# A change to a kernel

A Trainium2 kernel in raw Bass. Each change is traced through the code before it is run; then its result is given, and at the end why.

## The inputs

From the reference program:

~~~python
D_MODEL = 1024
BATCH = 1
SEQ = 512
DEPTH = 2
CTX_LEN = 256
GRID_W = 64
D_MIX = D_MODEL
W_ATTN = D_MIX // 4
W_FOURIER = D_MIX // 4
W_CONV = D_MIX // 4
W_POOL = D_MIX // 4
HEAD_DIM = 64
N_Q_HEADS = W_ATTN // HEAD_DIM
N_KV_HEADS = 2
Q_PER_KV = N_Q_HEADS // N_KV_HEADS
N_FOURIER_HEADS = 4
FOURIER_HEAD_DIM = W_FOURIER // N_FOURIER_HEADS
CONV_WIDTH = 31
POOL_WINDOWS = (2, 4, 8, 16)
POOL_GROUP = W_POOL // len(POOL_WINDOWS)
D_FF = -(-(8 * D_MODEL) // (3 * 256)) * 256
ROPE_THETA = 10000.0
Q_BLOCK = 128
EPS = 1e-6
ATTN_SCALE = HEAD_DIM ** -0.5
OFF_Q = 0
OFF_K = OFF_Q + N_Q_HEADS * HEAD_DIM
OFF_V = OFF_K + N_KV_HEADS * HEAD_DIM
OFF_F = OFF_V + N_KV_HEADS * HEAD_DIM
OFF_C = OFF_F + W_FOURIER
OFF_P = OFF_C + 2 * W_CONV
D_IN = OFF_P + W_POOL
RET_HEADS = 8
RET_DK = 64
RET_DV = 128
RET_CHUNK = 128
CONV_W = 1024
CONV_K = 3
MLA_HEADS = 8
MLA_NOPE = 128
MLA_ROPE = 64
MLA_DV = 128
Q_LORA = 384
KV_LORA = 256
ATTN_BLOCK = 128
ROPE_BASE = 10000.0
def setup_inputs(seed=0):
    out = dict(first_inputs(seed))
    for name, value in second_inputs(seed + 1).items():
        if name != "x":
            out[name + "_2"] = value
    return out
def setup_inputs(seed=0):
    import zlib
    import numpy as np
    out = dict(_drawn_inputs(seed))
    spreads = {}
    factors = {'g_norm1': 3.294,
     'q_norm_g': 8.0,
     'k_norm_g': 8.0,
     'conv_dw_b': 4.54,
     'conv_ln_g': 6.771,
     'conv_ln_b': 6.039,
     'pool_scale': 5.072,
     'post_norm_2': 3.716,
     'even_conv_b_2': 30.727,
     'ret_gn_2': 6.412,
     'q_a_norm_2': 8.0,
     'kv_a_norm_2': 4.925}
    for name, (base, spread) in spreads.items():
        noise = np.random.default_rng([zlib.crc32(name.encode()), seed]).standard_normal(out[name].shape)
        drawn = base * np.exp(spread * noise) if base else spread * noise
        out[name] = __import__('jax').numpy.asarray(drawn.astype(out[name].dtype))
    for name, factor in factors.items():
        out[name] = (out[name] * factor).astype(out[name].dtype)
    return out
~~~

## The kernel

This version passes the check below. Parts that the changes do not touch are left out, as marked.

~~~python
from contextlib import ExitStack
import numpy as np
import concourse.bass as bass
from concourse import mybir
F32 = mybir.dt.float32
F32R = mybir.dt.float32r
I32 = mybir.dt.int32
ALU = mybir.AluOpType
ACT = mybir.ActivationFunctionType
AX = mybir.AxisListType
P = 128
NX, NC = 512, 256
NT = NX + NC
DC = 8
FH = 11
EPS = 1e-6
RAW = 4
# ... lines 18 to 21 left out
SEGS = [(0, NX), (NX, NC)]
# ... lines 23 to 28 left out
        self.name, self.kc, self.n, self.j0, self.at = name, kc, n, j0, at
# ... lines 30 to 44 left out
GEMMS = plan()
GEMM = {g.name: g for g in GEMMS}
# ... lines 47 to 81 left out
def wait(eng, sem, value):
    if isinstance(value, int) and value <= 0:
        return
    eng.wait_ge(sem, value)
def build_program(nc, d):
    stack = ExitStack()
    with stack:
# ... lines 89 to 92 left out
        def sb(name, width, dt=F32):
# ... lines 94 to 97 left out
        X = Xf[:, :].rearrange("p (c t) -> p c t", c=DC)
# ... lines 99 to 114 left out
        def pa(name):
            a, w = PAR[name]
            return par[:, a:a + w]
# ... lines 118 to 140 left out
        W = [sb(f"work{s}", NT) for s in range(8)]
# ... lines 142 to 149 left out
        fsilu, fh = sb("ffn_silu", NT), sb("ffn_h", NT)
        endB = top[0]
        phase()
        QK = sb("ret_qk", 8 * NX)[:, :].rearrange("p (c t) -> p c t", c=8)
        VE = sb("ret_v", 4 * 1024)[:, :].rearrange("p (b f) -> p b f", b=4)
# ... lines 155 to 157 left out
        Y = at("layer_y", 8 * NX, F32, region + 16 * NX * 4)[:, :].rearrange("p (c t) -> p c t", c=8)
# ... lines 159 to 173 left out
        LAT = at("latent", 5 * NX, F32, region + 8 * NX * 4)[:, :].rearrange("p (c t) -> p c t", c=5)
        WL = [at(f"work_latent{s}", NX, F32, region + s * NX * 4) for s in range(8)]
        WY = [at(f"work_out{s}", NX, F32, region + (8 + s) * NX * 4) for s in range(8)]
        Y2 = at("layer_y2", 8 * NX, F32, region)[:, :].rearrange("p (c t) -> p c t", c=8)
# ... lines 178 to 181 left out
        G = [ps("prod0", 1024), ps("prod1", 1024)]
        M0, M1, MM = ps("misc0", 1024), ps("misc1", 512), ps("misc2", 512)
        SUMS = 1000
        def sem(name):
            return stack.enter_context(nc.semaphore(name))
        raw_landed = [sem(f"raw_landed{s}") for s in range(RAW)]
        hi_ready, lo_ready = sem("hi_ready"), sem("lo_ready")
        panel_done = sem("panel_done")
        bank_free = [sem("bank_free0"), sem("bank_free1")]
        mod_step, afac_ready, c_ready, c_landed = sem("mod_step"), sem("afac_ready"), sem("c_ready"), sem("c_landed")
        half_landed = [sem("half_landed0"), sem("half_landed1")]
# ... lines 193 to 198 stand in the diff
        conv_tick, dve_step, act_step = sem("conv_tick"), sem("dve_step"), sem("act_step")
        ft_ready, ft_copied, dft_landed, dft_used, fy_copied = (
            sem("ft_ready"), sem("ft_copied"), [sem("dft_landed0"), sem("dft_landed1")], sem("dft_used"), sem("fy_copied"))
        mp_ready, rb_ready, turned, turn_copied = sem("mp_ready"), sem("rb_ready"), sem("turned"), sem("turn_copied")
        qk_normed, rot_ready, rope_done = sem("qk_normed"), sem("rot_ready"), sem("rope_done")
        scores_ready, negmax_ready, exp_done = sem("scores_ready"), sem("negmax_ready"), sem("exp_done")
        probs_ready, probsT_ready, probsT_copied, pv_done = (
            sem("probs_ready"), sem("probsT_ready"), sem("probsT_copied"), sem("pv_done"))
        gated = sem("gated")
        ln_sum, ln_centered, ln_scaled, ln_act, pool_ready = (
            sem("ln_sum"), sem("ln_centered"), sem("ln_scaled"), sem("ln_act"), sem("pool_ready"))
        h_hi, h_lo = sem("h_hi"), sem("h_lo")
        decay_landed, ret_scores, ret_masked, ret_pv, ret_copied, ret_normed = (
            [sem("decay_landed0"), sem("decay_landed1")], sem("ret_scores"), sem("ret_masked"), sem("ret_pv"), sem("ret_copied"), sem("ret_normed"))
        ce_tick, trig = sem("ce_tick"), sem("trig")
# ... lines 214 to 227 left out
        def freed(eng, j):
            wait(eng, bank_free[j % 2], j // 2 + 1)
        def last(name):
            return GEMM[name].j0 + GEMM[name].n - 1
# ... lines 232 to 251 left out
        def _(sp):
# ... lines 253 to 261 left out
            def panels(name, first=0, stop=None):
                g = GEMM[name]
                def body(i, u):
# ... lines 265 to 272 left out
                    else:
                        wait(sp, lo_ready, j - RAW + 1)
# ... lines 275 to 278 left out
            sp.dma_start(X[:, :, :], d["xt"]).then_inc(x_landed, 16)
# ... lines 280 to 291 left out
            for c in range(DC):
                sp.wait_ge(resid_ready, DC + c + 1)
                sp.dma_start(d["out"][:, c, :], X[:, c, 0:NX]).then_inc(out_landed, 16)
            sp.wait_ge(out_landed, 16 * DC)
        @block.gpsimd
        def _(pool):
            for g in GEMMS:
# ... lines 299 to 301 left out
                    pool.wait_ge(hi_ready, j + 1)
                    nc.gpsimd.tensor_tensor(wlo[b][:, 0:w], raw[slot][:, 0:w], whi[b][:, 0:w].bitcast(F32),
                                            ALU.subtract).then_inc(lo_ready, 1)
# ... lines 305 to 311 stand in the diff
                def body(i, u):
                    j, b, used, _, _ = where(g, i, u)
                    p = 4 * i + u
                    pe.wait_ge(lo_ready, j + 1)
                    wait(pe, bank_free[b], used)
                    first = isinstance(p, int) and p == 0
                    tw = width(p) if callable(width) else width
                    segs = [s for s in SEGS if s[0] < tw]
                    for k in range(g.kc):
                        if first:
                            wait(pe, operand_lo, ready - g.kc + k + 1)
                        for q, (w, a) in enumerate(((whi, xh(k)), (whi, xl(k)), (wlo, xh(k)))):
                            for t0, tn in segs:
                                mm = pe.matmul(G[b][:, t0:t0 + tn], w[b][:, k * P:(k + 1) * P], a[:, t0:t0 + tn],
                                               start=(k == 0 and q == 0), stop=(k == g.kc - 1 and q == 2))
                    mm.then_inc(panel_done, 1)
# ... lines 328 to 343 stand in the diff
                    n["sq"] += 1
                pe.wait_ge(rs_ready, n["inst"] + 1)
                r = sq_tiles[2 + n["inst"] % 2]
                for tb in range(nb):
                    mm = pe.transpose(M0[:, tb * P:(tb + 1) * P], r[:, tb * P:(tb + 1) * P], ident)
                mm.then_inc(rb_ready, 1)
                n["inst"] += 1
            def turn(src, nb, free):
                free()
                half = 512 * (n["turn"] % 2) if nb == 4 else 0
                for tb in range(nb):
                    mm = pe.transpose(M0[:, half + tb * P:half + (tb + 1) * P], src[:, tb * P:(tb + 1) * P], ident)
                mm.then_inc(turned, 1)
                n["turn"] += 1
            def small_product(weights, source, segs, kc, m):
                wait(pe, operand_lo, n["op"])
                for k in range(kc):
                    for s, (t0, tn) in enumerate(segs):
                        mm = pe.matmul(M0[:, t0:t0 + tn], weights(k, m), source(k, s), start=(k == 0), stop=(k == kc - 1))
                mm.then_inc(mp_ready, 1)
                n["op"] += 1
            def rotate(chunk, perm):
                wait(pe, rope_done, n["rope"])
# ... lines 367 to 369 left out
            def attention(units, score, value, out, keys_tiles, ops_free):
                ends = head_ends(units)
                base = n["unit"]
                def scores(i):
# ... lines 374 to 376 left out
                    mm.then_inc(scores_ready, 1)
                def turn(i):
                    pe.wait_ge(probs_ready, base + i + 1)
                    wait(pe, probsT_copied, base + i)
                    for kb in range(units[i][3] // P):
                        mm = pe.transpose(M0[:, kb * P:(kb + 1) * P], keys_tiles[0][i % 2][:, kb * P:(kb + 1) * P], ident)
                    mm.then_inc(probsT_ready, 1)
                def weigh(i):
# ... lines 385 to 387 left out
                    if first:
                        done = sum(1 for e in ends if e < i)
                        wait(pe, operand_lo, n["op"] + done - ops_free + 1)
                    o = out(h, q0)
                    for kb in range(nk // P):
                        mm = pe.matmul(o, value(h, k0 // P + kb), keys_tiles[1][i % 2][:, kb * P:(kb + 1) * P],
                                       start=(kb == 0), stop=(kb == nk // P - 1))
                    mm.then_inc(pv_done, 1)
                scores(0)
                for i in range(len(units)):
                    if i + 1 < len(units):
                        scores(i + 1)
                    turn(i)
# ... lines 401 to 403 left out
                n["unit"] += len(units)
                n["op"] += len(ends)
# ... lines 406 to 412 stand in the diff
                freed(pe, g.j0 + 7)
                pe.wait_ge(small_landed, 16 * (l + 1))
                freed(pe, g.j0 + 12)
                turn(W[5], NT // P, lambda: None)
                pe.wait_ge(turn_copied, n["turn"])
                nb = width // P
                fb = 6 * l
                for tb in range(nb):
                    wait(pe, ft_copied, fb + tb - 1)
                    for c in range(2):
                        mm = pe.matmul(M0[:, 512 * (tb % 2) + 256 * c:512 * (tb % 2) + 256 * c + 256],
                                       PR[:, c, tb * P:(tb + 1) * P], dftd, start=True, stop=True)
                    mm.then_inc(ft_ready, 1)
                freed(pe, g.j0 + g.n - 1)
                freed(pe, g.j0 + g.n - 2)
                for tb in range(nb):
                    pe.wait_ge(ft_copied, fb + tb + 1)
                    pe.wait_ge(dft_landed[tb % 2], 16 * ((fb + tb) // 2 + 1))
                    t0, tn = SEGS[tb // 4]
                    lastb = tb == 3 or tb == 5
                    for c in range(2):
                        for q in range(2):
                            mm = pe.matmul(G[c][:, t0:t0 + tn], ftok[:, tb * 512 + c * 256 + q * P:tb * 512 + c * 256 + (q + 1) * P],
                                           dft[tb % 2][:, q * tn:(q + 1) * tn], start=(tb in (0, 4) and q == 0),
                                           stop=(lastb and q == 1))
                    mm.then_inc(dft_used, 1)
# ... lines 439 to 442 left out
                wait(pe, operand_lo, n["op"])
# ... lines 444 to 448 left out
                pe.wait_ge(rope_done, n["rope"])
# ... lines 450 to 460 left out
                wait(pe, operand_lo, n["op"])
                pe.wait_ge(conv_tick, CONV * (2 * len(segs)) + (CONV * 4 if l else 0))
                for c in range(2):
                    for t0, tn in segs:
                        mm = pe.matmul(M0[:, t0:t0 + tn], ones, acc[:, c, t0:t0 + tn], start=(c == 0), stop=(c == 1))
                mm.then_inc(ln_sum, 1)
                rms(2, width, W)
                pe.wait_ge(ln_act, 2 * (l + 1))
                for m in range(2):
                    small_product(lambda k, m: wpw[:, k, m * P:(m + 1) * P], lambda k, s: acc[:, k, segs[s][0]:segs[s][0] + segs[s][1]],
                                  segs, 2, m)
                pe.wait_ge(pool_ready, 2 * (l + 1))
# ... lines 473 to 485 stand in the diff
                freed(pe, j)
                turn((vfD if name == "ov" else vfE)[j % 2], NX // P, lambda: wait(pe, turn_copied, n["turn"] - 1))
            def ev_after(p):
                if p >= 1:
                    turn_value("ev", GEMM["ev"].j0 + p - 1)
                rotate(QK[:, p, :], co("perm2"))
            big("ev", xh, xl, NX, ready=n["op"], after=ev_after)
            turn_value("ev", last("ev"))
            pe.wait_ge(turn_copied, n["turn"])
            pe.wait_ge(rope_done, n["rope"])
            def ret_score(h):
                part = slice(64 * (h % 2), 64 * (h % 2) + 64)
                wait(pe, ret_masked, h - 1)
                for jb, c0, cn in RET_AT:
                    o = G[h % 2][:, c0:c0 + cn] if c0 < 1024 else M0[:, 512 * (h % 2):512 * (h % 2) + cn]
                    mm = pe.matmul(o, QK[part, 4 + h // 2, jb * P:(jb + 1) * P], QK[part, h // 2, jb * P:NX],
                                   start=True, stop=True)
                mm.then_inc(ret_scores, 1)
            ret_score(0)
            for h in range(8):
# ... lines 506 to 508 left out
                wait(pe, ret_copied, h - 1)
                o = (M1, MM)[h % 2]
                for q, (jb, c0, cn) in enumerate(RET_AT):
                    mm = pe.matmul(o[:, jb * P:NX], VE[:, jb, h * P:(h + 1) * P], scT[h % 2][:, c0:c0 + cn],
                                   start=(q == 0), stop=(q == 3))
                mm.then_inc(ret_pv, 1)
            for h in range(8):
                rms(1, NX, W, free=lambda: wait(pe, ret_normed, h))
            big("eg", xh, xl, NX, ready=n["op"])
            n["op"] += 8
            big("eout0", lambda k: MH[:, k, :], lambda k: ML[:, k, :], NX, ready=n["op"])
# ... lines 520 to 527 stand in the diff
            rms(3, NX, WL)
            rms(2, NX, WL, free=lambda: pe.wait_ge(t_ready, 8 * DC + 3))
            n["op"] += 5
            rotate(kr[:, 0:NX], co("perm2"))
            big("oq", xh, xl, NX, ready=n["op"] - 2)
            for c in range(4):
                freed(pe, GEMM["oq"].j0 + 8 + c)
                rotate(QR[:, 2 * c:2 * c + 2, :], co("perm2"))
            big("ok", lambda k: XH[:, 3 + k, :], lambda k: XL[:, 3 + k, :], NX, ready=n["op"])
            big("ov", lambda k: XH[:, 3 + k, :], lambda k: XL[:, 3 + k, :], NX, ready=n["op"],
                after=lambda p: turn_value("ov", GEMM["ov"].j0 + p - 1) if p else None)
            turn_value("ov", last("ov"))
            pe.wait_ge(turn_copied, n["turn"])
            pe.wait_ge(rope_done, n["rope"])
            def score2(unit, o):
                h, q0, _, nk = unit
                part = slice(64 * (h % 2), 64 * (h % 2) + 64)
                yield pe.matmul(o[:, 0:nk], QN[:, h, q0:q0 + P], KN[:, h, 0:nk], start=True, stop=False)
                piece = QR[part, 2 * (h // 2) + q0 // 256, q0 % 256:q0 % 256 + P]
                yield pe.matmul(o[:, 0:nk], piece, kr[part, 0:nk], start=False, stop=True)
# ... lines 548 to 557 stand in the diff
                    return
                w = KC_OF[j_static] * P
                act.wait_ge(raw_landed[j_static % RAW], 16 * (rnd + 1))
                nc.scalar.activation(whi[j_static % 2][:, 0:w], raw[j_static % RAW][:, 0:w], ACT.Copy).then_inc(hi_ready, 1)
            def stage(name, evac=None, after=None):
                g = GEMM[name]
                def body(i, u):
                    j, b, _, _, _ = where(g, i, u)
                    act.wait_ge(panel_done, j + 1)
                    if evac is not None:
                        evac(i, u, G[b], bank_free[b])
                    js = g.j0 + u + (4 * i if isinstance(i, int) else 4)
                    high(js + 2, (g.j0 + u + 2) // RAW + i + ring_shift(js + 2))
                    if after is not None:
                        after(i, u)
                each_panel(act, g, body)
            def rms(sources, width, Wt, ready):
                for c, src in enumerate(sources):
                    ready(c)
# ... lines 577 to 582 stand in the diff
                k, a = heads * width // P, 12 * (n["inst"] % 2)
                nc.scalar.activation(rootT[:, a:a + k], M0[:, SUMS:SUMS + k], ACT.Sqrt, bias=eps,
                                     scale=1.0 / dim).then_inc(sd_ready, 1)
                n["inst"] += 1
            def high_operand(dst, src, scale=None):
                if scale is None:
                    nc.scalar.activation(dst, src, ACT.Copy).then_inc(operand_hi, 1)
# ... lines 590 to 597 stand in the diff
                    n["t"] += 1
                    for s, (t0, tn) in enumerate([s for s in SEGS if s[0] < width]):
                        m = 2 * ((24 if which else 0) + c) + s
                        ins = nc.scalar.activation(XH[:, c, t0:t0 + tn], W[4 + c % 4][:, t0:t0 + tn], ACT.Identity,
# ... lines 602 to 609 stand in the diff
                    n["t"] += 1
                    high_operand(XH[:, dst + c, 0:NX], Wt[6 + c % 2][:, 0:NX])
            def mix_out(dst, width, scale=None):
                act.wait_ge(mp_ready, n["mp"] + 1)
                n["mp"] += 1
                high_operand(dst[:, 0:width], M0[:, 0:width], scale)
            def attention(units, scale, tiles, finish):
                ends = head_ends(units)
                base = n["unit"]
                def exps(i):
                    nk = units[i][3]
                    act.wait_ge(negmax_ready, base + i + 1)
                    wait(act, probsT_ready, base + i - 1 if i >= 2 else base)
# ... lines 623 to 625 left out
                def copies(i):
                    nk = units[i][3]
                    act.wait_ge(probsT_ready, base + i + 1)
                    wait(act, pv_done, base + i - 1 if i >= 2 else base)
                    nc.scalar.activation(tiles[1][i % 2][:, 0:nk], M0[:, 0:nk], ACT.Copy).then_inc(probsT_copied, 1)
# ... lines 631 to 642 left out
                n["unit"] += len(units)
# ... lines 644 to 646 left out
            high(0, ring_shift(0))
            high(1, ring_shift(0))
            act.wait_ge(x_landed, 16)
# ... lines 650 to 660 stand in the diff
                def win_out(i, u, src, free, l=l, segs=segs):
                    p = 4 * i + u
                    tw = win_width(l, p)
                    if p in (0, 2):
                        if p == 2:
                            freed(act, GEMM[f"win{l}"].j0 + 1)
# ... lines 667 to 676 left out
                    ins.then_inc(free, 1)
                stage(f"win{l}", win_out)
                n["turn"] += 1
                act.wait_ge(turned, n["turn"])
                nc.scalar.activation(vtok[:, 0:NT], M0[:, 0:NT], ACT.Copy).then_inc(turn_copied, 1)
                nb, fb = width // P, 6 * l
                for tb in range(2):
                    act.dma_start(dft[tb][:, 0:1024], d["dftx"][tb]).then_inc(dft_landed[tb % 2], 16)
                for tb in range(nb):
                    act.wait_ge(ft_ready, fb + tb + 1)
                    nc.scalar.activation(ftok[:, tb * 512:(tb + 1) * 512], M0[:, 512 * (tb % 2):512 * (tb % 2) + 512],
                                         ACT.Copy).then_inc(ft_copied, 1)
                for tb in range(2, nb):
                    act.wait_ge(dft_used, fb + tb - 1)
                    if tb < 4:
                        act.dma_start(dft[tb % 2][:, 0:1024], d["dftx"][tb]).then_inc(dft_landed[tb % 2], 16)
                    else:
                        act.dma_start(dft[tb % 2][:, 0:512], d["dftc"][tb - 4]).then_inc(dft_landed[tb % 2], 16)
# ... lines 695 to 710 left out
                for c in range(2):
                    act.wait_ge(ln_scaled, 2 * l + c + 1)
                    nc.scalar.activation(acc[:, c, 0:width], acc[:, c, 0:width], ACT.Silu, scale=pa(f"lng{l}")[:, c:c + 1],
                                         bias=pa(f"lnb{l}")[:, c:c + 1]).then_inc(ln_act, 1)
                for m in range(2):
# ... lines 716 to 723 stand in the diff
                        if u % 2 == 0:
                            wait(act, bank_free[(g.j0 + u - 1) % 2], (g.j0 + u - 1) // 2 + 2 * i + 1)
                            nc.scalar.activation(fsilu[:, 0:width], src[:, 0:width], ACT.Silu).then_inc(free, 1)
                    def hidden(i, u, g=g):
                        if u % 2:
                            _, b, used, _, _ = where(g, i, u)
                            act.wait_ge(bank_free[b], used + 1)
                            nc.scalar.activation(HH[:, 2 * i + u // 2, 0:width], fh[:, 0:width], ACT.Copy).then_inc(h_hi, 1)
                    def mod_load(i, u, base, count):
                        if isinstance(i, int) and 4 * i + u >= count:
                            return
                        wait(act, mod_step, 4 * (MOD_ALL + base + 4 * i + u))
                        for q in range(2):
                            act.dma_start(mod_half[q][:, :], d["wmod"][MOD_ALL + base + 4 * i + u, :, q * NX:(q + 1) * NX]
                                          ).then_inc(half_landed[q], 16)
                    def hidden_and_mod(i, u, hidden=hidden, half=half):
                        if l == 0:
# ... lines 741 to 752 stand in the diff
            stage("eqk", lambda i, u, src, free: nc.scalar.activation(QK[:, 4 * i + u, :], src[:, 0:NX], ACT.Copy).then_inc(free, 1))
            for h in range(2):
                act.dma_start(decay[h][:, :], d["decay"][h]).then_inc(decay_landed[h], 16)
            def value_stage(name, tiles, dst):
                def out(i, u, src, free):
                    nc.scalar.activation(tiles[(GEMM[name].j0 + u) % 2][:, 0:NX], src[:, 0:NX], ACT.Copy).then_inc(free, 1)
                def by_token(p):
                    act.wait_ge(turned, n["turn"] + 1)
# ... lines 761 to 773 left out
            for h in range(8):
                rms([RT[:, h, :]], NX, W, lambda _: act.wait_ge(ret_copied, 8))
                root(NX, 128)
            def eg_out(i, u, src, free):
                wait(act, t_ready, n["t"] - 1)
                nc.scalar.activation(W[4 + u % 2][:, 0:NX], src[:, 0:NX], ACT.Silu).then_inc(free, 1)
# ... lines 780 to 786 left out
            def ce_out(i, u, src, free):
                if u == 3:
                    wait(act, t_ready, t0 + i)
                    nc.scalar.activation(ce_s[:, 0:NX], src[:, 0:NX], ACT.Silu).then_inc(free, 1)
            def ce_high(i, u):
                if u == 3:
                    act.wait_ge(t_ready, t0 + i + 1)
                    nc.scalar.activation(MH[:, i, :], ce_z[:, 0:NX], ACT.Copy).then_inc(operand_hi, 1)
# ... lines 795 to 811 stand in the diff
                    nc.scalar.activation(QN[:, p, :], src[:, 0:NX], ACT.Copy).then_inc(free, 1)
                else:
                    nc.scalar.activation(QR[:, 2 * (p - 8):2 * (p - 8) + 2, :],
                                         src[:, 0:NX].rearrange("p (a t) -> p a t", a=2), ACT.Copy).then_inc(free, 1)
            act.wait_ge(operand_lo, n["op"])
            stage("oq", oq_out)
            stage("ok", lambda i, u, src, free: nc.scalar.activation(KN[:, 4 * i + u, :], src[:, 0:NX], ACT.Copy).then_inc(free, 1))
            act.wait_ge(rope_done, 8 + 8 + 5)
            value_stage("ov", vfD, VO)
            gates = [0]
            def finish2(h, q0, qn):
                gates[0] += 1
# ... lines 824 to 839 stand in the diff
                r = rootT[:, a:a + k]
                wait(dve, rb_ready, n["inst"] - 1)
                link(nc.vector.reciprocal(r, r))
                nc.vector.tensor_copy(Wt[2 + n["inst"] % 2][:, 0:width].rearrange("p (k f) -> p k f", k=k),
                                      r.unsqueeze(2).broadcast_to([P, k, P // heads])).then_inc(rs_ready, 1)
                n["inst"] += 1
                dve.wait_ge(rb_ready, n["inst"])
# ... lines 847 to 855 left out
            def norm_mod(l, which, width):
                r = invert(width, W)
                ws = [s for s in SEGS if s[0] < width]
                def low(c):
                    dve.wait_ge(operand_hi, n["op"] + 1)
                    for s, (t0, tn) in enumerate(ws):
                        m = 2 * ((24 if which else 0) + c) + s
                        ins = nc.vector.scalar_tensor_tensor(XL[:, c, t0:t0 + tn], W[4 + c % 4][:, t0:t0 + tn],
                                                             pa(f"mod{l}")[:, m:m + 1],
                                                             XH[:, c, t0:t0 + tn].bitcast(F32), ALU.add, ALU.subtract)
                    ins.then_inc(operand_lo, 1)
                    n["op"] += 1
                for c in range(DC):
                    if c >= 4:
                        dve.wait_ge(operand_lo, n["op"] - 1)
                    for s, (t0, tn) in enumerate(ws):
                        a = 16 * which + 8 * s + c
                        ins = nc.vector.scalar_tensor_tensor(W[4 + c % 4][:, t0:t0 + tn], X[:, c, t0:t0 + tn], afac[:, a:a + 1],
                                                             r[:, t0:t0 + tn], ALU.mult, ALU.mult)
                    ins.then_inc(t_ready, 1)
                    n["t"] += 1
                    if c:
                        low(c - 1)
                low(DC - 1)
            def norm_plain(sources, gain, Wt, dst):
                r = invert(NX, Wt)
                k = len(sources)
                for c in range(k + 1):
                    if c < k:
                        wait(dve, operand_lo, n["op"] - (1 if c < 2 else 0))
                        nc.vector.scalar_tensor_tensor(Wt[6 + c % 2][:, 0:NX], sources[c], gain[:, c:c + 1], r,
                                                       ALU.mult, ALU.mult).then_inc(t_ready, 1)
# ... lines 888 to 899 stand in the diff
                n["rope"] += 1
                link(nc.vector.tensor_tensor(view(tmp), view(M1[:, 0:NX]), view(sinT[:, :]), ALU.mult))
                link(nc.vector.tensor_tensor(chunk, chunk, view(cosT[:, :]), ALU.mult))
                nc.vector.tensor_tensor(chunk, chunk, view(tmp), ALU.add).then_inc(rope_done, 1)
            def mod_product(k, u, halves, landed):
                for q in range(2):
                    dve.wait_ge(*landed(q))
                    wait(dve, mod_step, 4 * k + 2 * q)
# ... lines 908 to 921 left out
            def ring_mod(k):
                r = mod_ring(k)
                src = raw[r % RAW]
                mod_product(k, k, (src[:, 0:NX], src[:, NX:2 * NX]), lambda q: (raw_landed[r % RAW], 16 * (r // RAW + 1)))
            def half_mod(i, u, base, count):
                if isinstance(i, int) and 4 * i + u >= count:
                    return
                mod_product(4 * i + (MOD_ALL + base + u), u, [m[:, :] for m in mod_half],
                            lambda q: (half_landed[q], 64 * i + 16 * (base + u + 1)))
                if isinstance(i, int) and 4 * i + u == count - 1:
                    last_sums(MOD_ALL + base + count - 1)
            def modulation(l, which):
                m3 = pa(f"mod{l}").rearrange("p (m s) -> p m s", s=2)
                for s in range(2):
                    ins = nc.vector.scalar_tensor_tensor(afac[:, 16 * which + 8 * s:16 * which + 8 * s + 8],
# ... lines 937 to 946 stand in the diff
                        ins = nc.vector.scalar_tensor_tensor(X[:, p, t0:t0 + tn], G[b][:, t0:t0 + tn],
                                                             pa(f"mod{l}")[:, col:col + 1],
                                                             X[:, p, t0:t0 + tn], ALU.mult, ALU.add)
# ... lines 950 to 955 stand in the diff
                def tops(i):
                    nk = units[i][3]
# ... lines 958 to 989 left out
            for l in range(2):
                width, segs = tok(l)
# ... lines 992 to 1073 left out
                for m in range(2):
                    low_operand(XL[:, 4 + m, 0:width], M0[:, 0:width], XH[:, 4 + m, 0:width])
                for m in range(2):
                    low_operand(XL[:, 6 + m, 0:width], M0[:, 0:width], XH[:, 6 + m, 0:width], pa(f"psc{l}")[:, m:m + 1])
# ... lines 1078 to 1084 stand in the diff
                for half in range(2):
                    g = GEMM[f"fin{l}{half}"]
                    def hidden(i, u, g=g, l=l, half=half):
                        if l == 0 and u % 2 == 0:
                            half_mod(i, u, 30 * half, 22)
# ... lines 1090 to 1094 left out
                        dve.wait_ge(bank_free[1 - b], (g.j0 + u - 1) // 2 + 2 * i + 1)
                        wait(dve, h_lo, e)
                        nc.vector.tensor_tensor(fh[:, 0:width], fsilu[:, 0:width], G[b][:, 0:width], ALU.mult).then_inc(bank_free[b], 1)
                        dve.wait_ge(h_hi, e + 1)
                        c = 2 * i + u // 2
                        nc.vector.tensor_tensor(HL[:, c, 0:width], fh[:, 0:width], HH[:, c, 0:width].bitcast(F32),
                                                ALU.subtract).then_inc(h_lo, 1)
                        if l == 0:
# ... lines 1103 to 1109 stand in the diff
                    modulation(1, 0)
                    modulation(1, 1)
            norm_plain([X[:, c, 0:NX] for c in range(DC)], pa("pre")[:, 0:8], W, 0)
# ... lines 1113 to 1133 left out
            for h in range(8):
                dve.wait_ge(ret_scores, h + 1)
                dve.wait_ge(decay_landed[h % 2], 16 * (h // 2 + 1))
                wait(dve, ret_pv, h - 1)
                for jb, c0, cn in RET_AT:
                    src = G[h % 2][:, c0:c0 + cn] if c0 < 1024 else M0[:, 512 * (h % 2):512 * (h % 2) + cn]
# ... lines 1140 to 1161 left out
            def short_conv(i, u):
# ... lines 1163 to 1168 left out
                elif u == 1:
                    dve.wait_ge(bank_free[1 - b], (g.j0 + u - 1) // 2 + 2 * i + 1)
# ... lines 1171 to 1182 left out
                else:
                    dve.wait_ge(bank_free[1 - b], (g.j0 + u - 1) // 2 + 2 * i + 1)
# ... lines 1185 to 1192 left out
            g = GEMM["eout1"]
            freed(dve, last("eout0"))
            freed(dve, last("eout0") - 1)
            for p in range(8):
# ... lines 1197 to 1205 stand in the diff
            norm_plain([LAT[:, c, :] for c in range(3, 5)], pa("kva"), WL, 3)
            rope(kr[:, 0:NX], dprobs[0][:, 0:NX])
            for c in range(4):
                freed(dve, GEMM["oq"].j0 + 8 + c)
                rope(QR[:, 2 * c:2 * c + 2, :], dprobs[0][:, 0:NX], True)
            def finish2(unit, h, q0, qn):
                o = (M1, MM)[h % 2]
                dve.wait_ge(pv_done, unit)
                nc.vector.tensor_tensor(SG[:, h, :], o[:, 0:NX], SG[:, h, :], ALU.mult).then_inc(gated, 1)
                low_operand(XL[:, h, 0:NX], SG[:, h, :], XH[:, h, 0:NX])
            attention(units2, 192.0 ** -0.5, (dprobs, dprobsT), finish2, True)
            g = GEMM["oout"]
            for p in range(8):
# ... lines 1219 to 1224 stand in the diff
def chunked(v):
    return np.ascontiguousarray(np.asarray(v).reshape(-1, P).T)
def panel(w, cols):
# ... lines 1228 to 1243 left out
        for half in range(2):
# ... lines 1245 to 1372 left out
~~~

## The check

Each version is built for the chip and then run in the instruction-level simulator with its race detector on. The run must end, and the outputs must be finite and agree with the reference within bounds. A version can fail by a data race, a semaphore race, a deadlock, NaN or inf, wrong values, a read of memory that it has not written, or a refusal by the build. The simulator fills memory that was never written with NaN and refuses most reads of bytes that still belong to an earlier tile.

## Change 1, to the kernel above

~~~diff
--- before.py
+++ after.py
@@ -193,6 +193,7 @@
         par_landed, x_landed, small_landed = sem("par_landed"), sem("x_landed"), sem("small_landed")
         rope_landed, out_landed = sem("rope_landed"), sem("out_landed")
         sq_ready, sq_used, sd_ready, rs_ready = sem("sq_ready"), sem("sq_used"), sem("sd_ready"), sem("rs_ready")
+        square_ready, square_added = sem("square_ready"), sem("square_added")
         t_ready = sem("t_ready")
         operand_hi, operand_lo = sem("operand_hi"), sem("operand_lo")
         resid_ready = sem("resid_ready")
@@ -305,7 +306,7 @@
                 each_panel(pool, g, body)
         @block.tensor
         def _(pe):
-            n = dict(sq=0, inst=0, op=0, rope=0, unit=0, turn=0)
+            n = dict(sq=0, inst=0, op=0, rope=0, unit=0, turn=0, added=0)
             xh, xl = (lambda k: XH[:, k, :]), (lambda k: XL[:, k, :])
             def big(name, xh, xl, width, ready=0, after=None):
                 g = GEMM[name]
@@ -328,16 +329,21 @@
                     if after is not None:
                         after(p)
                 each_panel(pe, g, body)
-            def rms(nchunks, width, sq_tiles, by_head=False, free=None):
+            def rms(nchunks, width, sq_tiles, by_head=False, free=None, total=None):
                 h, nb = (2, width // P) if by_head else (1, width // P)
                 sel = co("half") if by_head else ones[:, 0:1]
                 wait(pe, sd_ready, n["inst"])
                 if free is not None:
                     free()
+                if total is not None:
+                    n["added"] += DC - 1
+                    pe.wait_ge(square_added, n["added"])
                 for c in range(nchunks):
-                    pe.wait_ge(sq_ready, n["sq"] + 1)
+                    if total is None:
+                        pe.wait_ge(sq_ready, n["sq"] + 1)
+                    square = sq_tiles[n["sq"] % 2] if total is None else total
                     for tb in range(nb):
-                        mm = pe.matmul(M0[:, SUMS + h * tb:SUMS + h * tb + h], sq_tiles[n["sq"] % 2][:, tb * P:(tb + 1) * P], sel,
+                        mm = pe.matmul(M0[:, SUMS + h * tb:SUMS + h * tb + h], square[:, tb * P:(tb + 1) * P], sel,
                                        start=(c == 0 and tb == 0), stop=(c == nchunks - 1 and tb == nb - 1),
                                        skip_group_check=True)
                     mm.then_inc(sq_used, 1)
@@ -406,7 +412,10 @@
             pe.wait_ge(par_landed, 32)
             for l in range(2):
                 width, segs = tok(l)
-                rms(DC, NT, W)
+                if l == 0:
+                    rms(DC, NT, W)
+                else:
+                    rms(1, NT, W, total=fh)
                 n["op"] += DC
                 big(f"win{l}", xh, xl, lambda p, l=l: win_width(l, p), ready=n["op"])
                 g = GEMM[f"win{l}"]
@@ -473,13 +482,13 @@
                 for m in range(2):
                     small_product(lambda k, m: wpl[:, m, :], lambda k, s: pp[:, m, PP_AT[s]:PP_AT[s] + segs[s][1]], segs, 1, m)
                 big(f"wout{l}", xh, xl, width, ready=n["op"])
-                rms(DC, width, W)
+                rms(1, width, W, total=W[1])
                 n["op"] += DC
                 for half in range(2):
                     big(f"fin{l}{half}", xh, xl, width, ready=n["op"])
                     pe.wait_ge(h_lo, FH * (2 * l + half + 1))
                     big(f"fout{l}{half}", lambda k: HH[:, k, :], lambda k: HL[:, k, :], width, ready=n["op"])
-            rms(DC, NX, W)
+            rms(1, NX, W, total=fh)
             n["op"] += DC
             big("eqk", xh, xl, NX, ready=n["op"])
             def turn_value(name, j):
@@ -520,8 +529,8 @@
             big("econv", xh, xl, NX, ready=n["op"])
             n["op"] += 8
             big("eout1", lambda k: MH[:, k, :], lambda k: ML[:, k, :], NX, ready=n["op"])
-            rms(DC, NX, W)
-            rms(DC, NX, W, free=lambda: pe.wait_ge(resid_ready, 1))
+            rms(1, NX, W, total=W[1])
+            rms(1, NX, W, free=lambda: pe.wait_ge(resid_ready, DC), total=W[1])
             n["op"] += DC
             big("oin", xh, xl, NX, ready=n["op"])
             freed(pe, GEMM["oin"].j0 + 5)
@@ -548,10 +557,10 @@
             attention(units2, score2, lambda h, kb: VO[:, kb, h * P:(h + 1) * P],
                       lambda h, q0: (M1, MM)[h % 2][:, q0:q0 + P], (dprobs, dprobsT), 2)
             big("oout", xh, xl, NX, ready=n["op"])
-            rms(DC, NX, WY)
+            rms(1, NX, WY, total=WY[1])
         @block.scalar
         def _(act):
-            n = dict(sq=0, inst=0, op=0, mp=0, t=0, unit=0, turn=0)
+            n = dict(sq=0, squared=0, added=0, inst=0, op=0, mp=0, t=0, unit=0, turn=0)
             eps = co("eps")
             def high(j_static, rnd):
                 if j_static >= NPANEL:
@@ -577,6 +586,13 @@
                     wait(act, sq_used, n["sq"] - 1)
                     nc.scalar.activation(Wt[n["sq"] % 2][:, 0:width], src, ACT.Square).then_inc(sq_ready, 1)
                     n["sq"] += 1
+            def square(c, src, width, tile, total, ready):
+                ready(c)
+                if c > 1:
+                    act.wait_ge(square_added, n["added"])
+                nc.scalar.activation((total if c == 0 else tile)[:, 0:width], src, ACT.Square).then_inc(square_ready, 1)
+                n["added"] += c > 0
+                n["sq"] += c == DC - 1
             def root(width, dim, heads=1):
                 act.wait_ge(sq_used, n["sq"])
                 wait(act, rs_ready, n["inst"] - 1)
@@ -590,8 +606,7 @@
                 else:
                     nc.scalar.activation(dst, src, ACT.Copy, scale=scale).then_inc(operand_hi, 1)
                 n["op"] += 1
-            def norm_mod(l, which, width, ready):
-                rms([X[:, c, 0:width] for c in range(DC)], width, W, ready)
+            def norm_mod(l, which, width):
                 root(width, 1024)
                 for c in range(DC):
                     act.wait_ge(t_ready, n["t"] + 1)
@@ -602,8 +617,7 @@
                                                    bias=pa(f"mod{l}")[:, m:m + 1])
                     ins.then_inc(operand_hi, 1)
                     n["op"] += 1
-            def norm_plain(sources, dim, Wt, ready, dst):
-                rms(sources, NX, Wt, ready)
+            def norm_plain(sources, dim, Wt, dst):
                 root(NX, dim)
                 for c in range(len(sources)):
                     act.wait_ge(t_ready, n["t"] + 1)
@@ -650,11 +664,9 @@
             for l in range(2):
                 width, segs = tok(l)
                 nseg = len(segs)
-                def whole(c, l=l):
-                    if l == 1 and c == 0:
-                        freed(act, last("fout01"))
-                        freed(act, last("fout01") - 1)
-                norm_mod(l, 0, NT, whole)
+                if l == 0:
+                    rms([X[:, c, 0:NT] for c in range(DC)], NT, W, lambda c: None)
+                norm_mod(l, 0, NT)
                 act.dma_start(cosT[:, :], d["cosx"]).then_inc(rope_landed, 16)
                 act.dma_start(sinT[:, :], d["sinx"]).then_inc(rope_landed, 16)
                 act.dma_start(smallw[:, :], d["small"][l]).then_inc(small_landed, 16)
@@ -716,8 +728,10 @@
                     mix_out(XH[:, 4 + m, :], width)
                 for m in range(2):
                     mix_out(XH[:, 6 + m, :], width, pa(f"psc{l}")[:, m:m + 1])
-                stage(f"wout{l}")
-                norm_mod(l, 1, width, lambda c, l=l: freed(act, GEMM[f"wout{l}"].j0 + c))
+                def chunk_square(c, g, width, tile, total):
+                    square(c, X[:, c, 0:width], width, tile, total, lambda c: freed(act, g.j0 + c))
+                stage(f"wout{l}", None, lambda i, u, l=l: chunk_square(4 * i + u, GEMM[f"wout{l}"], width, W[0], W[1]))
+                norm_mod(l, 1, width)
                 for half in range(2):
                     g = GEMM[f"fin{l}{half}"]
                     def silu(i, u, src, free, g=g):
@@ -741,12 +755,15 @@
                             mod_load(i, u, 30 * half, 22)
                         hidden(i, u)
                     stage(g.name, silu, hidden_and_mod)
-                    stage(f"fout{l}{half}", None, (lambda i, u, half=half: mod_load(i, u, 22 + 30 * half, 4 if half else 8))
-                          if l == 0 else None)
+                    def mod_and_square(i, u, half=half):
+                        if l == 0:
+                            mod_load(i, u, 22 + 30 * half, 4 if half else 8)
+                        if half:
+                            chunk_square(4 * i + u, GEMM[f"fout{l}1"], width, fsilu, fh)
+                    stage(f"fout{l}{half}", None, mod_and_square)
             act.wait_ge(rope_done, 8)
             act.dma_start(sinT[:, :].bitcast(I32), d["pos"]).then_inc(rope_landed, 16)
-            norm_plain([X[:, c, 0:NX] for c in range(DC)], 1024, W,
-                       lambda c: (freed(act, last("fout11")), freed(act, last("fout11") - 1)) if c == 0 else None, 0)
+            norm_plain([X[:, c, 0:NX] for c in range(DC)], 1024, W, 0)
             act.wait_ge(trig, 2)
             nc.scalar.activation(sinT[:, :], W[0][:, 0:NX], ACT.Sin).then_inc(act_step, 1)
             nc.scalar.activation(cosT[:, :], W[1][:, 0:NX], ACT.Sin).then_inc(act_step, 1)
@@ -795,17 +812,21 @@
             stage("econv", ce_out, ce_high)
             n["t"] += 8
             n["op"] += 8
-            stage("eout1")
-            rms([Y[:, c, :] for c in range(DC)], NX, W, lambda c: freed(act, last("eout1") - 7 + c))
+            stage("eout1", None, lambda i, u: square(4 * i + u, Y[:, 4 * i + u, :], NX, W[0], W[1],
+                                                     lambda c: freed(act, GEMM["eout1"].j0 + c)))
             root(NX, 1024)
-            norm_plain([X[:, c, 0:NX] for c in range(DC)], 1024, W, lambda c: act.wait_ge(resid_ready, c + 1), 0)
+            for c in range(DC):
+                square(c, X[:, c, 0:NX], NX, W[0], W[1], lambda c: act.wait_ge(resid_ready, c + 1))
+            norm_plain([X[:, c, 0:NX] for c in range(DC)], 1024, W, 0)
             def oin_out(i, u, src, free):
                 p = 4 * i + u
                 dst = LAT[:, p, :] if p < 5 else kr[:, 0:NX] if p == 5 else SG[:, p - 6, :]
                 nc.scalar.activation(dst, src[:, 0:NX], ACT.Silu if p > 5 else ACT.Copy).then_inc(free, 1)
             stage("oin", oin_out)
-            norm_plain([LAT[:, c, :] for c in range(3)], 384, WL, lambda c: freed(act, GEMM["oin"].j0 + c), 0)
-            norm_plain([LAT[:, c, :] for c in range(3, 5)], 256, WL, lambda c: freed(act, GEMM["oin"].j0 + 3 + c), 3)
+            rms([LAT[:, c, :] for c in range(3)], NX, WL, lambda c: None)
+            norm_plain([LAT[:, c, :] for c in range(3)], 384, WL, 0)
+            rms([LAT[:, c, :] for c in range(3, 5)], NX, WL, lambda c: None)
+            norm_plain([LAT[:, c, :] for c in range(3, 5)], 256, WL, 3)
             def oq_out(i, u, src, free):
                 p = 4 * i + u
                 if p < 8:
@@ -824,16 +845,23 @@
                 act.wait_ge(gated, gates[0])
                 high_operand(XH[:, h, 0:NX], SG[:, h, :])
             attention(units2, 192.0 ** -0.5, (dprobs, dprobsT), finish2)
-            stage("oout")
-            rms([Y2[:, c, :] for c in range(DC)], NX, WY, lambda c: freed(act, last("oout") - 7 + c))
+            stage("oout", None, lambda i, u: square(4 * i + u, Y2[:, 4 * i + u, :], NX, WY[0], WY[1],
+                                                    lambda c: freed(act, GEMM["oout"].j0 + c)))
             root(NX, 1024)
         @block.vector
         def _(dve):
-            n = dict(inst=0, op=0, t=0, step=0, rope=0, unit=0)
+            n = dict(inst=0, op=0, t=0, step=0, rope=0, unit=0, squared=0, added=0)
             def link(ins):
                 n["step"] += 1
                 ins.then_inc(dve_step, 1)
                 dve.wait_ge(dve_step, n["step"])
+            def add_square(c, width, tile, total):
+                n["squared"] += 1
+                if c:
+                    dve.wait_ge(square_ready, n["squared"])
+                    wait(dve, square_added, n["added"])
+                    nc.vector.tensor_tensor(total[:, 0:width], total[:, 0:width], tile[:, 0:width], ALU.add).then_inc(square_added, 1)
+                    n["added"] += 1
             def invert(width, Wt, heads=1):
                 dve.wait_ge(sd_ready, n["inst"] + 1)
                 k, a = heads * width // P, 12 * (n["inst"] % 2)
@@ -888,12 +916,16 @@
                         n["t"] += 1
                     if c:
                         low_operand(XL[:, dst + c - 1, 0:NX], Wt[6 + (c - 1) % 2][:, 0:NX], XH[:, dst + c - 1, 0:NX])
-            def norm_post(Yt, gain, Wt):
+            def norm_post(Yt, gain, Wt, squares=False):
                 r = invert(NX, Wt)
                 for c in range(DC):
                     t = Wt[4 + c % 2][:, 0:NX]
                     link(nc.vector.scalar_tensor_tensor(t, Yt[:, c, :], gain[:, c:c + 1], r, ALU.mult, ALU.mult))
                     nc.vector.tensor_tensor(X[:, c, 0:NX], X[:, c, 0:NX], t, ALU.add).then_inc(resid_ready, 1)
+                    if squares and c:
+                        add_square(c - 1, NX, Wt[0], Wt[1])
+                if squares:
+                    add_square(DC - 1, NX, Wt[0], Wt[1])
             def rope(chunk, tmp, three=False):
                 view = (lambda a: a.rearrange("p (a t) -> p a t", a=2)) if three else (lambda a: a)
                 dve.wait_ge(rot_ready, n["rope"] + 1)
@@ -937,10 +969,12 @@
                                                          m3[:, 8 + 24 * which:16 + 24 * which, s], 1.0,
                                                          pa(("g1", "g2")[which] + str(l)), ALU.add, ALU.mult)
                 link(ins)
-            def gated_add(name, l, segs, m0, after=None):
+            def gated_add(name, l, segs, m0, after=None, squares=None):
                 g = GEMM[name]
                 for p in range(g.n):
                     j, b, _, _, _ = where(g, 0, p)
+                    if p and squares is not None:
+                        add_square(p - 1, *squares)
                     dve.wait_ge(panel_done, j + 1)
                     for s, (t0, tn) in enumerate(segs):
                         col = 2 * (m0 + p) + s
@@ -950,6 +984,8 @@
                     ins.then_inc(bank_free[b], 1)
                     if after is not None:
                         after(p)
+                if squares is not None:
+                    add_square(7, *squares)
             def attention(units, scale, tiles, finish, masked, beside=None):
                 ends = head_ends(units)
                 base = n["unit"]
@@ -1078,7 +1114,7 @@
                 if l == 0:
                     last_sums(MOD_ALL - 1)
                     modulation(0, 1)
-                gated_add(f"wout{l}", l, segs, 16)
+                gated_add(f"wout{l}", l, segs, 16, None, (width, W[0], W[1]))
                 freed(dve, last(f"wout{l}"))
                 freed(dve, last(f"wout{l}") - 1)
                 norm_mod(l, 1, width)
@@ -1103,7 +1139,8 @@
                             half_mod(i, u, 30 * half, 22)
                     each_panel(dve, g, hidden)
                     gated_add(f"fout{l}{half}", l, segs, 40,
-                              (lambda p, half=half: half_mod(0, p, 22 + 30 * half, 4 if half else 8)) if l == 0 else None)
+                              (lambda p, half=half: half_mod(0, p, 22 + 30 * half, 4 if half else 8)) if l == 0 else None,
+                              (width, fsilu, fh) if half else None)
                 freed(dve, last(f"fout{l}1"))
                 freed(dve, last(f"fout{l}1") - 1)
                 if l == 0:
@@ -1197,9 +1234,10 @@
                 j, b = g.j0 + p, (g.j0 + p) % 2
                 dve.wait_ge(panel_done, j + 1)
                 nc.vector.tensor_tensor(Y[:, p, :], G[b][:, 0:NX], Y[:, p, :], ALU.add).then_inc(bank_free[b], 1)
+                add_square(p, NX, W[0], W[1])
             freed(dve, last("eout1"))
             freed(dve, last("eout1") - 1)
-            norm_post(Y, pa("post")[:, 0:8], W)
+            norm_post(Y, pa("post")[:, 0:8], W, True)
             dve.wait_ge(resid_ready, 8)
             norm_plain([X[:, c, 0:NX] for c in range(DC)], pa("pre")[:, 8:16], W, 0)
             norm_plain([LAT[:, c, :] for c in range(3)], pa("qa"), WL, 0)
@@ -1219,6 +1257,7 @@
                 j, b = g.j0 + p, (g.j0 + p) % 2
                 dve.wait_ge(panel_done, j + 1)
                 nc.vector.tensor_copy(Y2[:, p, :], G[b][:, 0:NX]).then_inc(bank_free[b], 1)
+                add_square(p, NX, WY[0], WY[1])
             freed(dve, last("oout"))
             freed(dve, last("oout") - 1)
             norm_post(Y2, pa("post")[:, 8:16], WY)
~~~

### Trace

1. Hunks in order.
 - Semaphores `square_ready` and `square_added` are added.
 - PE: counter `added`; `rms` gets `total`, which waits on `square_added` instead of `sq_ready` and reads one summed tile. Callers: `fh` for layer 1's first norm and for eqk; `W[1]` after wout, eout1 and norm_post; `WY[1]` after oout. The second `free` now waits for `resid_ready` of `DC`.
 - ACT: `square` writes `total` (c = 0) or `tile` and increments `square_ready`; `norm_mod` and `norm_plain` no longer call `rms`; squares move into `stage` for wout, fout1, eout1 and oout.
 - DVE: `add_square` accumulates `tile` into `total` and increments `square_added`; it is called from `gated_add`, the eout1 and oout loops, and `norm_post`.

2. Handshake, by hand, for wout of layer 0. ACT c=0 writes `W[1]`, `square_ready` = 1. c=1 writes `W[0]`, `square_ready` = 2, ACT `added` = 1. c=2 waits `square_added` >= 1. DVE `add_square(0)` only counts; `add_square(1)` waits `square_ready` >= 2 and adds, giving `square_added` = 1; ACT's c=2 then overwrites `W[0]`. At c=7 ACT waits for 6, and DVE's last add brings 7. PE waits `n["added"]` = 7. Each overwrite of `tile` is ordered by `act.wait_ge(square_added, n["added"])`.

3. Can the interleaving in `stage` deadlock against `gated_add`? DVE updates panel p, increments `bank_free`, and at p+1 first runs `add_square(p)`, which needs ACT's square p. ACT's square p needs `freed(act, g.j0 + p)`, given already, and adds up to p-1, which DVE ran before panel p. `high(js + 2, ...)` precedes `after`, so PE has its next weights. No cycle here.

4. Does layer 0's fout1 with modulation loads close a cycle? DVE `half_mod` at p waits for the DMA that ACT issues at body p. ACT reaches body p after square p-1, which needs adds up to p-2 and `bank_free` of panel p-1, both earlier on DVE. `mod_load` waits on `mod_step` of product p-1, also earlier on DVE. This closes.

5. Buffers in fout1: `fsilu` and `fh` were last touched by fin. ACT's first square there waits for `bank_free` of fout01 panel 0, which DVE increments after all its `hidden` work, and there DVE waits for `h_hi`, which ACT's own reads of `fh` increment. For wout, the first write of `W[1]` follows DVE's panel 0, and PE's earlier reads precede `panel_done` (matmuls complete in program order by the Trainium skill's TensorE page). Widths: the fout01 total covers the layer-0 width and is read by `rms(1, NT, W, total=fh)`; layer 0's first norm uses `NT`. `tok` is left out.

6. New operands: an SBUF `tensor_tensor` on DVE and a Square ACTIVATE from SBUF into SBUF; both are ordinary elementwise operations for those engines. PE reads `total` as float32 just as it read the square tiles.

7. Counters of `sq_used`. PE increments it once per chunk, and `n["sq"] += 1` stands in the chunk loop unconditionally, so a total adds 1. ACT adds `n["sq"] += c == DC - 1`, also 1. `root` waits `act.wait_ge(sq_used, n["sq"])`; these agree.

8. Do the counts of `sq_ready` agree too? PE's ordinary path waits `pe.wait_ge(sq_ready, n["sq"] + 1)`. The printed increment of `sq_ready` is in ACT's `rms`: `ACT.Square).then_inc(sq_ready, 1)`. The new `square` increments `square_ready` instead. Before the change each PE chunk had exactly one `sq_ready` increment. After it, every total raises PE's `n["sq"]` by 1 with no `sq_ready` increment.

9. Run it. Let S be the squares made by ordinary `rms` calls before wout0: 8 from the first norm plus layer 0's later ones, including the two of `rms(2, width, W)`. After them PE `n["sq"]` = S and `sq_ready` = S. The wout0 total: PE `n["sq"]` = S+1, `sq_used` = S+1, `sq_ready` = S. The fout01 total (`rms(1, NT, W, total=fh)`, at the head of layer 1): `n["sq"]` = S+2, `sq_used` = S+2, `sq_ready` still S.

10. The next ordinary `rms` in layer 1, at the latest the printed `rms(2, width, W)` before the LN products, needs `sq_ready` >= S+3 for its first chunk. ACT's `n["sq"]` is S+2. Its first square waits `sq_used` >= S+1, satisfied, and makes `sq_ready` S+1. If a second square follows, it waits for S+2, satisfied, and makes S+2. A third square would wait `sq_used` >= S+3, which only PE's blocked chunk can give. With one or two squares, ACT instead reaches `root`, waiting `sq_used` >= S+3 or S+4. PE stays short of S+3 in every case.

11. Could another increment fill the gap of two? Some ACT lines of layer 1 are left out, but the old kernel balanced one increment per chunk, and the diff adds none to `sq_ready`. ACT is a strict FIFO queue, so no later square can pass the blocked one. DVE then waits on `sd_ready` in `invert` and stops as well.

12. Remaining places. In eout1 the two consecutive totals in `W[1]` are separated by `root`'s wait on `sq_used`; `norm_post` adds square c-1 after residual c, which ACT's `resid_ready` wait of c+1 allows. The plain LAT `rms` calls would suffer the same offset, later.

13. Weighing: the add chain and buffer reuse close, but the `sq_ready` threshold is ahead of its producer by two from layer 1's first ordinary norm. This holds on every schedule and comes before any output is written. The forecast is a hang between PE and ACT in layer 1.

Verdict before the run: it deadlocks (chance of passing: 3 in 100).

### Result

The version deadlocked.

~~~text
DeadlockException: Deadlock detected!
simulate(): machine quiescent with 39 timeline(s) still parked — deadlock:
  core 0 I-1050: parked on SemWait { wait: SyncWait { sync_type: semaphore, id: 104, ant_name: Some("hi_ready"), wait_mode: sem_ge_imm, wait_value: Some(97), wait_reg: None }, receive_overhead_ns: 35 }
  core 0 I-11553: parked on SemWait { wait: SyncWait { sync_type: semaphore, id: 121, ant_name: Some("sq_used"), wait_mode: sem_ge_imm, wait_value: Some(17), wait_reg: None }, receive_overhead_ns: 4 }
  core 0 I-14701: parked on SemWait { wait: SyncWait { sync_type: semaphore, id: 122, ant_name: Some("sd_ready"), wait_mode: sem_ge_imm, wait_value: Some(9), wait_reg: None }, receive_overhead_ns: 11 }
  core 0 I-450: parked on SemWait { wait: SyncWait { sync_type: semaphore, id: 105, ant_name: Some("lo_ready"), wait_mode: sem_ge_imm, wait_value: Some(97), wait_reg: None }, receive_overhead_ns: 0 }
[cut]
~~~

## Trying a fix

Steps 8 to 10 found it. The parked `sq_used` wait for 17 fits ACT's `root` at S+3, with S likely 14, and `sd_ready` 9 fits DVE's `invert`; PE's own wait is cut. PE must deduct totals from its `sq_ready` threshold, once for all callers, retaining tile parity.

~~~diff
--- before.py
+++ after.py
@@ -341,5 +341,5 @@
                 for c in range(nchunks):
                     if total is None:
-                        pe.wait_ge(sq_ready, n["sq"] + 1)
+                        pe.wait_ge(sq_ready, n["sq"] + 1 - n["added"] // (DC - 1))
                     square = sq_tiles[n["sq"] % 2] if total is None else total
                     for tb in range(nb):
~~~

Every total adds `DC - 1` to PE's `added` and 1 to its `sq`, so the deduction leaves exactly the ordinary squares, in layer 1, the retention norms and the LAT norms. `sq_used` and tile parity stay matched with ACT. The later totals in `fh`, `W[1]` and `WY[1]` have not run yet; their waits close on paper, but aliases in left-out lines could still hide a race. A pass is likely. Chance of passing: 84 in 100.

The patched version passed the check.

The run confirms the deduction: the hang is gone, and the later totals in `fh`, `W[1]` and `WY[1]` completed without a reported race; the patched version was not run on a chip. The patch cures the fault and gives up no overlap or part of the change. Reading S as 14 guesses at left-out calls. The shared `rms` covers every printed caller, so no other place needs mending.

## Why change 1 failed

The rule, from the code: a wait for at least a count can end only if its threshold is no higher than the sum of the increments that can arrive without that wait having ended. Before the change, each chunk in PE's `rms` had one ACT square with `.then_inc(sq_ready, 1)`, so `n["sq"]` could serve as both wait value and tile index. A chip would hang too (not run): the Trainium skill's page on debugging hangs names unsatisfiable semaphore waits as a cause.

The trace in hindsight. Steps 8 to 10 decided it, and they hold. Step 9 left S symbolic because calls are left out. Step 12 is false in "would suffer the same offset": before the LAT calls six totals have passed (wout0, fout01, wout1, fout11, eout1, `norm_post`), so the offset would be six. The passing run settles, for the simulator, the doubts of steps 3, 4 and 5 about interleaving and buffer reuse, since the patched version leaves those lines unchanged. Step 5's `tok` and step 10's first direct call rested on left-out lines.

To carry over. When some trips of a loop move to a new semaphore but keep the shared trip counter, recount every wait derived from that counter against the increments that the old semaphore still receives.
